# Step schedule of the gated-delta and sliding-window jobs retimed, and two VectorE PSUM copies moved to ScalarE

A Trainium2 kernel in raw Bass, reviewed for correctness before it was run.

## The reference

~~~python
import jax
import jax.numpy as jnp
from jax import lax
import numpy as np
D_MODEL = 2048
BATCH = 1
SEQ = 256
DEPTH = 1
GDN_HEAD_DIM = 128
GDN_HEADS = D_MODEL // GDN_HEAD_DIM
GDN_WIDTH = GDN_HEADS * GDN_HEAD_DIM
CONV_K = 4
CHUNK = 64
SWA_HEAD_DIM = 64
SWA_Q_HEADS = D_MODEL // SWA_HEAD_DIM
SWA_KV_HEADS = SWA_Q_HEADS // 8
SWA_Q_WIDTH = SWA_Q_HEADS * SWA_HEAD_DIM
SWA_KV_WIDTH = SWA_KV_HEADS * SWA_HEAD_DIM
WINDOW = 128
N_BRANCH = 2
D_FF = 4 * D_MODEL
PROJ_SIZES = (3 * GDN_WIDTH, GDN_WIDTH, GDN_HEADS, GDN_HEADS, SWA_Q_WIDTH, SWA_KV_WIDTH, SWA_KV_WIDTH, N_BRANCH * D_MODEL)
D_IN = 3 * GDN_WIDTH + GDN_WIDTH + 2 * GDN_HEADS + SWA_Q_WIDTH + 2 * SWA_KV_WIDTH + N_BRANCH * D_MODEL
NORM_EPS = 1e-6
kernel_name = "hybrid_gdn_swa_gated_parallel_trunk"
def rms_norm(x, gain):
    xf = x.astype(jnp.float32)
    y = xf * lax.rsqrt(jnp.mean(xf * xf, axis=-1, keepdims=True) + NORM_EPS)
    return (y * gain.astype(jnp.float32)).astype(x.dtype)
def l2_normalize(x):
    xf = x.astype(jnp.float32)
    return xf * lax.rsqrt(jnp.sum(xf * xf, axis=-1, keepdims=True) + NORM_EPS)
def causal_depthwise_conv(x, w):
    return lax.conv_general_dilated(
        x, w[:, None, :].astype(x.dtype), window_strides=(1,), padding=[(w.shape[0] - 1, 0)],
        dimension_numbers=("NWC", "WIO", "NWC"), feature_group_count=x.shape[-1])
def alibi_slopes(n_heads):
    return 2.0 ** (-8.0 * jnp.arange(1, n_heads + 1, dtype=jnp.float32) / n_heads)
def gated_delta_rule(q, k, v, g, beta):
    B, T, H, Dk = q.shape
    Dv = v.shape[-1]
    N = T // CHUNK
    f32 = jnp.float32
    def to_chunks(t):
        return t.astype(f32).reshape(B, N, CHUNK, H, -1).transpose(0, 3, 1, 2, 4)
    q = to_chunks(q) * (Dk ** -0.5)
    k = to_chunks(k)
    v = to_chunks(v)
    g = to_chunks(g[..., None])[..., 0]
    beta = to_chunks(beta[..., None])
    decay = jnp.cumsum(g, axis=-1)
    idx = jnp.arange(CHUNK)
    causal = idx[:, None] >= idx[None, :]
    strict = idx[:, None] > idx[None, :]
    gamma = jnp.exp(jnp.where(causal, decay[..., :, None] - decay[..., None, :], -jnp.inf))
    k_beta = k * beta
    a_low = jnp.where(strict, jnp.einsum("bhnid,bhnjd->bhnij", k_beta, k) * gamma, 0.0)
    rhs = jnp.concatenate([v * beta, k_beta * jnp.exp(decay)[..., None]], axis=-1)
    sol = lax.linalg.triangular_solve(a_low + jnp.eye(CHUNK, dtype=f32), rhs,
                                      left_side=True, lower=True, unit_diagonal=True)
    u, w = sol[..., :Dv], sol[..., Dv:]
    qk = jnp.einsum("bhnid,bhnjd->bhnij", q, k) * gamma
    q_dec = q * jnp.exp(decay)[..., None]
    k_dec = k * jnp.exp(decay[..., -1:] - decay)[..., None]
    chunk_decay = jnp.exp(decay[..., -1])
    def step(state, inp):
        qk_n, q_n, w_n, u_n, k_n, d_n = inp
        v_new = u_n - jnp.einsum("bhcd,bhde->bhce", w_n, state)
        o_n = jnp.einsum("bhcd,bhde->bhce", q_n, state) + jnp.einsum("bhij,bhje->bhie", qk_n, v_new)
        state = state * d_n[..., None, None] + jnp.einsum("bhcd,bhce->bhde", k_n, v_new)
        return state, o_n
    xs = tuple(jnp.moveaxis(t, 2, 0) for t in (qk, q_dec, w, u, k_dec, chunk_decay))
    _, o = lax.scan(step, jnp.zeros((B, H, Dk, Dv), f32), xs)
    return o.transpose(1, 0, 3, 2, 4).reshape(B, T, H, Dv)
def gdn_branch(qkv, z, b_logit, a_logit, conv_w, a_log, dt_bias, norm_g):
    B, T, _ = qkv.shape
    f32 = jnp.float32
    qkv_c = jax.nn.silu(causal_depthwise_conv(qkv, conv_w))
    q, k, v = jnp.split(qkv_c, 3, axis=-1)
    def heads(t):
        return t.reshape(B, T, GDN_HEADS, GDN_HEAD_DIM)
    q = l2_normalize(heads(q))
    k = l2_normalize(heads(k))
    beta = jax.nn.sigmoid(b_logit.astype(f32))
    g = -jnp.exp(a_log.astype(f32)) * jax.nn.softplus(a_logit.astype(f32) + dt_bias.astype(f32))
    o = gated_delta_rule(q, k, heads(v), g, beta)
    o = rms_norm(o, norm_g) * jax.nn.silu(heads(z).astype(f32))
    return o.reshape(B, T, GDN_WIDTH).astype(qkv.dtype)
def sliding_window_gqa(q, k, v, sinks):
    B, T, _ = q.shape
    NB = T // WINDOW
    G = SWA_Q_HEADS // SWA_KV_HEADS
    f32 = jnp.float32
    qb = q.reshape(B, NB, WINDOW, SWA_KV_HEADS, G, SWA_HEAD_DIM)
    def band(t):
        tb = t.reshape(B, NB, WINDOW, SWA_KV_HEADS, SWA_HEAD_DIM)
        prev = jnp.pad(tb, ((0, 0), (1, 0), (0, 0), (0, 0), (0, 0)))[:, :-1]
        return jnp.concatenate([prev, tb], axis=2)
    kb, vb = band(k), band(v)
    scores = jnp.einsum("bnqkgd,bnskd->bnkgqs", qb, kb).astype(f32) * (SWA_HEAD_DIM ** -0.5)
    qi = jnp.arange(WINDOW)[:, None]
    sj = jnp.arange(2 * WINDOW)[None, :]
    dist = qi + WINDOW - sj
    in_window = (dist >= 0) & (dist < WINDOW)
    after_start = (jnp.arange(NB)[:, None, None] > 0) | (sj >= WINDOW)[None]
    valid = in_window[None] & after_start
    slopes = alibi_slopes(SWA_Q_HEADS).reshape(SWA_KV_HEADS, G)
    bias = -slopes[:, :, None, None] * dist.astype(f32)
    scores = jnp.where(valid[None, :, None, None], scores + bias, -jnp.inf)
    sink = sinks.astype(f32).reshape(SWA_KV_HEADS, G)[:, :, None, None]
    m = jnp.maximum(scores.max(axis=-1, keepdims=True), sink)
    p = jnp.exp(scores - m)
    probs = (p / (p.sum(axis=-1, keepdims=True) + jnp.exp(sink - m))).astype(v.dtype)
    o = jnp.einsum("bnkgqs,bnskd->bnqkgd", probs, vb)
    return o.reshape(B, T, SWA_Q_WIDTH)
def setup_inputs(seed: int = 0) -> dict:
    key = jax.random.key(seed)
    ks = jax.random.split(key, 16)
    f32 = jnp.float32
    nrm = lambda k, shape, scale: jax.random.normal(k, shape, f32) * scale
    dt = jnp.exp(jax.random.uniform(ks[5], (DEPTH, GDN_HEADS), f32, np.log(1e-3), np.log(1e-1)))
    return {
        "x": jax.random.normal(ks[0], (BATCH, SEQ, D_MODEL), f32),
        "norm1_g": 1.0 + nrm(ks[1], (DEPTH, D_MODEL), 0.02),
        "w_in": nrm(ks[2], (DEPTH, D_MODEL, D_IN), D_MODEL ** -0.5),
        "conv_w": nrm(ks[3], (DEPTH, CONV_K, 3 * GDN_WIDTH), CONV_K ** -0.5),
        "a_log": jnp.log(jax.random.uniform(ks[4], (DEPTH, GDN_HEADS), f32, 1.0, 16.0)),
        "dt_bias": dt + jnp.log(-jnp.expm1(-dt)),
        "gdn_norm_g": 1.0 + nrm(ks[6], (DEPTH, GDN_HEAD_DIM), 0.02),
        "attn_sinks": nrm(ks[7], (DEPTH, SWA_Q_HEADS), 0.5),
        "w_branch_gdn": nrm(ks[8], (DEPTH, GDN_WIDTH, D_MODEL), GDN_WIDTH ** -0.5),
        "w_branch_swa": nrm(ks[9], (DEPTH, SWA_Q_WIDTH, D_MODEL), SWA_Q_WIDTH ** -0.5),
        "w_out": nrm(ks[10], (DEPTH, D_MODEL, D_MODEL), D_MODEL ** -0.5),
        "norm2_g": 1.0 + nrm(ks[11], (DEPTH, D_MODEL), 0.02),
        "w_ff_up": nrm(ks[12], (DEPTH, D_MODEL, D_FF), D_MODEL ** -0.5),
        "w_ff_down": nrm(ks[13], (DEPTH, D_FF, D_MODEL), D_FF ** -0.5),
        "final_norm_g": 1.0 + nrm(ks[14], (D_MODEL,), 0.02),
    }
def reference(x, norm1_g, w_in, conv_w, a_log, dt_bias, gdn_norm_g, attn_sinks, w_branch_gdn,
              w_branch_swa, w_out, norm2_g, w_ff_up, w_ff_down, final_norm_g):
    split_points = [int(s) for s in np.cumsum(PROJ_SIZES)[:-1]]
    for l in range(DEPTH):
        h = rms_norm(x, norm1_g[l])
        proj = h @ w_in[l]
        qkv_g, z, b_logit, a_logit, q_s, k_s, v_s, gate_logits = jnp.split(proj, split_points, axis=-1)
        y_gdn = gdn_branch(qkv_g, z, b_logit, a_logit, conv_w[l], a_log[l], dt_bias[l],
                           gdn_norm_g[l]) @ w_branch_gdn[l]
        y_swa = sliding_window_gqa(q_s, k_s, v_s, attn_sinks[l]) @ w_branch_swa[l]
        gates = jax.nn.sigmoid(gate_logits.astype(jnp.float32)).astype(x.dtype)
        g_gdn, g_swa = jnp.split(gates, N_BRANCH, axis=-1)
        x = x + (g_gdn * y_gdn + g_swa * y_swa) @ w_out[l]
        h = rms_norm(x, norm2_g[l])
        x = x + jnp.square(jax.nn.relu(h @ w_ff_up[l])) @ w_ff_down[l]
    return rms_norm(x, final_norm_g)
_drawn_inputs = setup_inputs
def setup_inputs(seed=0):
    import zlib
    import numpy as np
    out = dict(_drawn_inputs(seed))
    spreads = {}
    factors = {'norm1_g': 4.347,
     'gdn_norm_g': 8.0,
     'attn_sinks': 142.203,
     'norm2_g': 12.745,
     'final_norm_g': 21.416}
    for name, (base, spread) in spreads.items():
        noise = np.random.default_rng([zlib.crc32(name.encode()), seed]).standard_normal(out[name].shape)
        drawn = base * np.exp(spread * noise) if base else spread * noise
        out[name] = jnp.asarray(drawn.astype(out[name].dtype))
    for name, factor in factors.items():
        out[name] = (out[name] * factor).astype(out[name].dtype)
    return out
~~~

## The kernel before

This version passed the check below.

Parts that the change does not touch are left out, as marked.

~~~python
from contextlib import ExitStack
import concourse.bass as bass
from concourse import mybir
import numpy as np
ALU = mybir.AluOpType
ACT = mybir.ActivationFunctionType
F32 = mybir.dt.float32
F32R = mybir.dt.float32r
AX_X = mybir.AxisListType.X
P = 128
T = 256
NT = T // P
D = 2048
KT = D // P
DFF = 4 * D
NB = 512
HG = 4
NG = 4
C = 64
NCH = T // C
U = NT * HG
HQ = 8
CK = 2
CPO = KT // CK
RING = 4
AHEAD = 3
EPS = 1e-6
NEG = -3.0e38
LEVELS = 5
OUT_SWA = 4 * NG
OUT_MIX1 = OUT_SWA + 5
OUT_MIX2 = OUT_MIX1 + 8
OUT_WO = OUT_MIX2 + 8
OUT_FF = OUT_WO + 4
FF_UP, FF_DOWN = 8, 4
CH_FF = OUT_FF * CPO
CH_HALF = FF_UP * CPO + FF_DOWN * 2 * CPO
N_CHUNKS = CH_FF + 2 * CH_HALF
G, BETA, BHALF, K_OUT, Q_OUT, K_DEC, DCOL, CHDEC0, CHDEC1 = range(9)
M_AT, M_X, M_U, M_V, M_B0, M_B1, M_KQ = range(7)
ITEM_K, ITEM_Q, ITEM_V, ITEM_Z = range(4)
FRONT = {ITEM_K: 0, ITEM_Q: 1, ITEM_V: 25, ITEM_Z: 37}
BANK = {ITEM_K: 0, ITEM_Q: 2, ITEM_V: 2, ITEM_Z: 2}
TAPS = {ITEM_K: (0, 1, 2), ITEM_Q: (3, 5, 7), ITEM_V: (26, 28, 31)}
TANH = {ITEM_K: 3, ITEM_Q: 9, ITEM_V: 32}
SILU = {ITEM_K: 4, ITEM_Q: 10, ITEM_V: 33}
BACK = {ITEM_K: 9, ITEM_Q: 15, ITEM_V: 34}
NORM = {ITEM_K: 13, ITEM_Q: 19}
ROWS, TK, TQ, KKQ, INV, QTM, OT = 11, 15, 21, 22, 25, 40, 63
P1, P2, P3 = (40, 45, 50, 55), (42, 47, 52, 57), (44, 49, 54, None)
SCORE = tuple(4 + 8 * s // 3 for s in range(8))
PTURN = tuple(h + 4 for h in SCORE)
PV = tuple(h + 7 for h in SCORE)
def hybrid_trunk(nc, x, weights, w_ba, colp_d, rowp_d, masks_d, dist_d, fgain_d, out):
    with ExitStack() as ctx:
        def sb(name, shape, dt=F32, where=ctx):
            return where.enter_context(nc.sbuf_tensor(name, shape, dt))
        def sem(name):
            return ctx.enter_context(nc.semaphore(name))
        raw = sb("raw", [P, RING, CK * NB])
        w_hi = sb("w_hi", [P, RING, CK * NB], F32R)
        w_lo = sb("w_lo", [P, RING, CK * NB], F32R)
        hT_hi = sb("hT_hi", [P, KT, T], F32R)
        hT_lo = sb("hT_lo", [P, KT, T], F32R)
# ... lines 65 to 75 left out
        with ExitStack() as mixers:
            og_hi = sb("og_hi", [P, KT, T], F32R, mixers)
            og_lo = sb("og_lo", [P, KT, T], F32R, mixers)
            with ExitStack() as gdn:
# ... lines 80 to 88 left out
                S = sb("S", [P, HG, P], where=gdn)
# ... lines 90 to 117 left out
        acc = ctx.enter_context(nc.psum_tensor("acc", [P, 2, NT, NB], F32))
        J = ctx.enter_context(nc.psum_tensor("J", [P, 4, NB], F32))
# ... lines 120 to 128 left out
        RH = mats[:, M_B0].rearrange("p u c -> p (u c)")
        VO = mats[:, M_V].rearrange("p u c -> p (u c)")
# ... lines 131 to 142 left out
        def wide(a, n):
            return a.unsqueeze(2).broadcast_to([a.shape[0], a.shape[1], n])
        def over(a, n):
            return a.unsqueeze(1).broadcast_to([a.shape[0], n, a.shape[1]])
        step_begun = sem("step_begun")
        params_in, x_in, x_back, raw_in = sem("params_in"), [sem(f"x_in{i}") for i in range(4)], [sem(f"x_back{i}") for i in range(4)], [sem(f"raw_in{i}") for i in range(RING)]
        hi_ready, lo_ready, chunk_used = sem("hi_ready"), sem("lo_ready"), sem("chunk_used")
        ssq_x, sum_link, sum_ready, half_ready, r_x, nat_a, nat_d = (
            sem(n) for n in ("ssq_x", "sum_link", "sum_ready", "half_ready", "r_x", "nat_a", "nat_d"))
        turn_T, turn_hi, turn_lo = sem("turn_T"), sem("turn_hi"), sem("turn_lo")
        wba_ready, ba_done, ba_link, ba_act = (sem(n) for n in ("wba_ready", "ba_done", "ba_link", "ba_act"))
        g_ready, decay_done, sc_ready = sem("g_ready"), sem("decay_done"), sem("sc_ready")
        rawg_a, rawg_d, par_ready = sem("rawg_a"), sem("rawg_d"), sem("par_ready")
        front_T, conv_0, conv_tap, tanh_done, silu_done, back_T = (
            sem(n) for n in ("front_T", "conv_0", "conv_tap", "tanh_done", "silu_done", "back_T"))
        vb_done, nsq_done, nssq_done, nr_link, nr_done, norm_done = (
            sem(n) for n in ("vb_done", "nsq_done", "nssq_done", "nr_link", "nr_done", "norm_done"))
        qk_T, kq_a, kq_d = sem("qk_T"), sem("kq_a"), sem("kq_d")
        rows_rhs, rows_done, arg_done, exp_done, mask_done = (
            sem(n) for n in ("rows_rhs", "rows_done", "arg_done", "exp_done", "mask_done"))
        kkq_done, at_ready, x0_link, xu_link, x0_ready, u0_ready, bt_ready, vpass, vcopy, zpass, inv_done = (
            sem(n) for n in ("kkq_done", "at_ready", "x0_link", "xu_link", "x0_ready", "u0_ready", "bt_ready", "vpass", "vcopy", "zpass", "inv_done"))
        qt_done, qt_copied, kdec_done = sem("qt_done"), sem("qt_copied"), sem("kdec_done")
        s_ready, p1_done, rh_done, p2_done, vo_done, o_done, p3_done = (
            sem(n) for n in ("s_ready", "p1_done", "rh_done", "p2_done", "vo_done", "o_done", "p3_done"))
        osq_done, ossq_done, or_done, on_done, o_T, og_f, og_hi_done, og_lo_done = (
            sem(n) for n in ("osq_done", "ossq_done", "or_done", "on_done", "o_T", "og_f", "og_hi_done", "og_lo_done"))
        kv_a, kv_d, kv_T, kT_done, sq_a, sq_d = (sem(n) for n in ("kv_a", "kv_d", "kv_T", "kT_done", "sq_a", "sq_d"))
        dist_in, qfix_done, fix_done, q_T, qT_a, qT_d = (
            sem(n) for n in ("dist_in", "qfix_done", "fix_done", "q_T", "qT_a", "qT_d"))
        score_done, bias_done, max_link, negm_done, exps_done = (
            sem(n) for n in ("score_done", "bias_done", "max_link", "negm_done", "exps_done"))
        p_T, pT_copied, pv_done, l_link, oS_done = (sem(n) for n in ("p_T", "pT_copied", "pv_done", "l_link", "oS_done"))
        oS_T, os_hi_done, os_lo_done = sem("oS_T"), sem("os_hi_done"), sem("os_lo_done")
        gate_done, merged, merge_link = sem("gate_done"), sem("merged"), sem("merge_link")
# ... lines 178 to 182 left out
        def _(sp):
            for i in range(4):
                sp.dma_start(xres[:, :, i * NB:(i + 1) * NB], x[:, :, i * NB:(i + 1) * NB]).then_inc(x_in[i], 16)
            for dst, src in ((masks, masks_d), (colp, colp_d), (rowp, rowp_d)):
                sp.dma_start(dst[:], src).then_inc(params_in, 16)
            sp.dma_start(w_ba_sb, w_ba).then_inc(params_in, 16)
            for i in range(RING):
# ... lines 190 to 208 left out
        def _(pe):
            mm, tr = nc.tensor.matmul, nc.tensor.transpose
            def output(c0, par, aT_hi, aT_lo, free, jobs=None, nch=CPO, h0=0, before=None):
                for c in range(nch):
                    if before:
# ... lines 214 to 256 left out
            def gdn_step(h, g):
                for n in range(4):
                    if h == FRONT[n]:
                        pe.wait_ge(rawg_a, 4 * g + (n + 1))
                        if n == ITEM_K:
                            pe.wait_ge(og_f, 2 * g + 2)
# ... lines 263 to 267 left out
                for n in (ITEM_K, ITEM_Q, ITEM_V):
                    if h == BACK[n]:
# ... lines 270 to 276 left out
                        ins.then_inc(back_T, 1)
                if h == TK or h == TQ:
                    n = 0 if h == TK else 1
                    pe.wait_ge(norm_done, 2 * g + (n + 1))
                    src = qn if n else kn
                    for t in range(NT):
                        for m in range(HG):
                            ins = tr(J[:, 2 * n + t, m * P:(m + 1) * P], src[:, t, m * P:(m + 1) * P], ident)
                    ins.then_inc(qk_T, 1)
                if h == ROWS:
                    pe.wait_ge(rows_rhs, 2 * g + 2)
                    pe.wait_ge(conv_tap, 9 * g + 6)
                    mm(J[:, 2], chunk_ones, mat(M_B0), start=True, stop=True)
                    mm(J[:, 3], chunk_ones, mat(M_B1), start=True, stop=True).then_inc(rows_done, 1)
                if h == KKQ:
                    pe.wait_ge(kq_a, 2 * g + 2)
                    pe.wait_ge(kq_d, g + 1)
                    pe.sem_inc(step_begun, 1)
                    for bank in range(2):
                        for u in range(U):
                            t, hd = divmod(u, HG)
                            for ck in range(2):
                                c = 2 * t + ck
                                kc = kq[:, hd, c * P + ck * C:c * P + ck * C + C]
                                qc = kq[:, hd, c * P + (1 - ck) * C:c * P + (1 - ck) * C + C]
                                ins = mm(J[ck * C:ck * C + C, 2 + bank, u * C:(u + 1) * C], kc,
                                         qc if bank else kc, start=True, stop=True)
                    ins.then_inc(kkq_done, 1)
                def per_chunk(bank, lhs, rhs, done):
# ... lines 306 to 332 left out
                for c in range(NCH):
# ... lines 334 to 343 left out
                    if h == P2[c]:
# ... lines 345 to 350 left out
                        ins.then_inc(p2_done, 1)
                    if h == P3[c]:
                        pe.wait_ge(vo_done, NCH * g + (c + 1))
                        if c == 0:
                            pe.wait_ge(kdec_done, g + 1)
                        for hd in range(HG):
                            ins = mm(J[:, 2, hd * P:(hd + 1) * P], kn[kr, t, hd * P:(hd + 1) * P],
                                     VO[kr, hd * P:(hd + 1) * P], start=True, stop=True)
                        ins.then_inc(p3_done, 1)
                if h == OT:
                    pe.wait_ge(on_done, g + 1)
                    turn_group(qn, 0, o_T)
            def swa_step(h, j):
                if h == 2:
                    pe.wait_ge(qfix_done, j + 1)
                    pe.wait_ge(fix_done, j + 1)
                    turn_group(qfix, 0, q_T)
                for s in range(HQ):
                    r = slice((s % 2) * C, (s % 2) * C + C)
                    pb = s % 2
                    if h == SCORE[s]:
                        if s == 0:
                            pe.wait_ge(qT_a, j + 1)
                            pe.wait_ge(qT_d, j + 1)
                            pe.wait_ge(fix_done, j + 1)
                        if s >= 2:
# ... lines 377 to 412 left out
                    gall = sc[:, G].rearrange("p t h -> p (t h)")
                    for i, lhs in enumerate((tri, chunk_ones, tri_swap)):
                        mm(J[:, 1, i * 32:(i + 1) * 32], lhs, gall, start=True, stop=True)
                    mm(J[:, 1, 96:160], ones, sc[:, CHDEC0:CHDEC1 + 1].rearrange("p c t h -> p (c t h)"),
                       start=True, stop=True).then_inc(decay_done, 1)
            def nat_block(k):
                def ready(i):
                    pe.wait_ge(nat_a, 4 * k + i + 1)
                    pe.wait_ge(nat_d, 4 * k + i + 1)
                return ready
            def window(w, jobs):
                for n in range(4):
                    free = [] if isinstance(w, int) and n < 2 else [(rawg_a, 4 * w + (n - 1)), (rawg_d, 4 * w + (n - 1))]
                    turned = turning(0, nat1, nat_block(0)) if isinstance(w, int) and n == 0 else None
                    output(w * (4 * CPO) + n * CPO, n % 2, hT_hi, hT_lo, free, jobs, h0=16 * n, before=turned)
            pe.wait_ge(params_in, 64)
            window(0, decay_step)
            with pe.Fori(1, NG) as w:
                window(w, lambda h: gdn_step(h, w - 1))
            def kv_step(h):
                gdn_step(h, NG - 1)
                if h == 66:
                    pe.wait_ge(kv_a, 1)
                    pe.wait_ge(kv_d, 1)
                    for m in range(4):
                        for t in range(NT):
                            ins = tr(J[:, 2 + m // 2, (m % 2) * T + t * P:(m % 2) * T + (t + 1) * P],
                                     kdup[:, t, m * P:(m + 1) * P], ident)
                    ins.then_inc(kv_T, 1)
            free5 = [[(rawg_a, 15), (rawg_d, 15)], [(rawg_a, 16), (rawg_d, 16)], [(kv_a, 1), (kv_d, 1)],
                     [(sq_a, 1), (sq_d, 1)], [(sq_a, 2), (sq_d, 2)]]
            for n in range(5):
                output((OUT_SWA + n) * CPO, n % 2, hT_hi, hT_lo, free5[n], kv_step, h0=16 * n)
            pe.wait_ge(og_hi_done, 2 * NG)
            pe.wait_ge(og_lo_done, 2 * NG)
            pe.wait_ge(kT_done, 1)
            pe.wait_ge(sq_a, 3)
            pe.wait_ge(sq_d, 3)
            def mix1(j):
                c0 = j * (2 * CPO) + OUT_MIX1 * CPO
                output(c0, 1, hT_hi, hT_lo, [(gate_done, j)], lambda h: swa_step(h, j), h0=0)
                output(c0 + CPO, 0, og_hi, og_lo, [(sq_a, 4), (sq_d, 4), (merged, j)], lambda h: swa_step(h, j), h0=16)
            mix1(0)
            with pe.Fori(1, 4) as j:
# ... lines 457 to 461 left out
            for i in range(4):
                turned = turning(1, xres, lambda b: pe.wait_ge(merged, 5 + b)) if i == 0 else None
                output((OUT_WO + i) * CPO, 1 - i % 2, og_hi, og_lo, [(x_added, i - 1)] if i >= 2 else [(gate_done, 8)],
                       before=turned)
            def up_out(p, c0, prev, free, before=None):
                def job(h):
                    if prev is not None and h == 2:
# ... lines 469 to 495 left out
        def _(act):
            A = nc.scalar.activation
            def split(q, k):
# ... lines 499 to 502 left out
                if not isinstance(q, int) or RING * q + k > RING - 1:
                    act.wait_ge(chunk_used, RING * q + (k - RING + 1))
                A(w_hi[:, slot], raw[:, slot], ACT.Copy).then_inc(hi_ready, 1)
            def output(q0, jobs, epilogue, nch=CPO, h0=0, turned=None):
                for c in range(nch):
                    split(q0, c + AHEAD)
# ... lines 509 to 514 left out
            def turn(k, i):
# ... lines 516 to 524 left out
                ins.then_inc(turn_hi, 1)
            def squares(i, dst):
                w = slice(i * NB, (i + 1) * NB)
                for t in range(NT):
                    ins = A(dst[:, t, w], xres[:, t, w], ACT.Square, accum_out=part[:, t, i:i + 1])
                ins.then_inc(ssq_x, 1)
            def norm_rows(k, dst):
                act.wait_ge(r_x, k + 1)
                for i in range(4):
                    w = slice(i * NB, (i + 1) * NB)
                    A(dst[:, 0, w], xres[:, 0, w], ACT.Copy, scale=stat[:, 2:3]).then_inc(nat_a, 1)
            def gdn_step(h, g):
                if h == FRONT[ITEM_Z]:
# ... lines 538 to 542 left out
                for n in (ITEM_K, ITEM_Q, ITEM_V):
                    if h == FRONT[n]:
                        act.wait_ge(front_T, 4 * g + (n + 1))
                        if n == ITEM_K:
                            act.wait_ge(par_ready, g + 1)
                        else:
                            if n == ITEM_V:
# ... lines 550 to 559 left out
                for n, dst, dst3 in ((ITEM_K, kn, kn3), (ITEM_Q, qn, qn3)):
                    if h == BACK[n]:
                        act.wait_ge(back_T, 3 * g + (n + 1))
                        for u in range(U):
                            ins = A(dst3[:, u], J[:, BANK[n] + u // HG, (u % HG) * P:(u % HG + 1) * P], ACT.Square,
                                    accum_out=rg[:, 0 if n == ITEM_K else 1, u:u + 1])
                        ins.then_inc(nsq_done, 1)
                    if h == NORM[n]:
                        act.wait_ge(nr_done, 2 * g + (n + 1))
                        for u in range(U):
                            ins = A(dst3[:, u], J[:, BANK[n] + u // HG, (u % HG) * P:(u % HG + 1) * P], ACT.Copy,
                                    scale=rg[:, n, u:u + 1])
                        ins.then_inc(norm_done, 1)
                if h == TK:
                    act.wait_ge(qk_T, 2 * g + 1)
                    dst = kq[:, :, 0:T].rearrange("p h (a c) -> p h a c", a=4)[:, :, 0:4:3]
                    A(dst, J[:, 0].rearrange("p (h a c) -> p h a c", h=HG, a=2), ACT.Copy).then_inc(kq_a, 1)
                if h == TQ:
                    act.wait_ge(qk_T, 2 * g + 2)
                    for t in range(NT):
                        ins = A(kq[:, :, t * T + C:t * T + C + P], J[:, 2 + t].rearrange("p (h t) -> p h t", h=HG), ACT.Copy)
                    ins.then_inc(kq_a, 1)
                if h == ROWS:
                    act.wait_ge(arg_done, g + 1)
                    A(mat(M_X), mat(M_X), ACT.Exp)
                    A(mat(M_U), mat(M_U), ACT.Exp, scale=-1.0)
                    A(mat(M_B0), J[:, 3].rearrange("p (u c) -> p u c", u=U), ACT.Copy).then_inc(exp_done, 1)
                for lv in range(LEVELS):
                    if h == INV + 3 * lv:
                        act.wait_ge(vpass, LEVELS * g + (lv + 1))
                        A(mat(M_V), J[:, 0].rearrange("p (u c) -> p u c", u=U), ACT.Copy).then_inc(vcopy, 1)
                if h == QTM:
                    act.wait_ge(qt_done, g + 1)
# ... lines 593 to 596 left out
                for c in range(NCH):
                    if h == P2[c]:
                        act.wait_ge(p2_done, NCH * g + (c + 1))
                        A(VO, J[:, 1], ACT.Copy).then_inc(vo_done, 1)
                for t in range(NT):
                    if h == P2[2 * t + 1] + 1:
                        act.wait_ge(o_done, NCH * g + (2 * t + 2))
                        for u in range(t * HG, (t + 1) * HG):
                            ins = A(cT2[:, u * P:(u + 1) * P], qn3[:, u], ACT.Square, accum_out=rg[:, 2, u:u + 1])
                        ins.then_inc(osq_done, 1)
                if h == OT:
                    for b in range(2):
                        act.wait_ge(og_f, 2 * g + (3 + b))
                        A(og_hi[:, bass.ds(g * HG + 2 * b, 2), :], cT[:, 2 * b:2 * b + 2], ACT.Copy).then_inc(og_hi_done, 1)
            def swa_step(h, j):
                if h == 0:
                    act.wait_ge(sq_d, 4)
                    act.wait_ge(sq_a, 4)
                    A(qfix[:], xres[:, :, bass.ds(j * NB, NB)], ACT.Copy).then_inc(qfix_done, 1)
                if h == 2:
                    act.wait_ge(q_T, j + 1)
                    A(qTs[:, 0:2], J[:, 0].rearrange("p (a t) -> p a t", a=2), ACT.Copy).then_inc(qT_a, 1)
                for s in range(HQ):
                    pb = s % 2
                    if h == SCORE[s]:
                        act.wait_ge(negm_done, HQ * j + (s + 1))
                        if s >= 2:
                            act.wait_ge(p_T, HQ * j + (s - 1))
                        A(prob[:, pb, 0:P], sbuf_s[:, pb, 0:P], ACT.Exp, bias=negm[:, s, 0:1], accum_out=lsum[:, s, 0:1])
                        A(prob[:, pb, P:3 * P], sbuf_s[:, pb, P:3 * P], ACT.Exp, bias=negm[:, s, 1:2],
                          accum_out=lsum[:, s, 1:2])
                        A(esink[:, s], negm[:, s], ACT.Exp, bias=slf[:, 1, s:s + 1]).then_inc(exps_done, 1)
                    if h == PTURN[s]:
                        act.wait_ge(p_T, HQ * j + (s + 1))
                        A(probT[:, pb], J[:, 2, 0:3 * P], ACT.Copy).then_inc(pT_copied, 1)
                if h == 31:
                    act.wait_ge(oS_T, j + 1)
# ... lines 634 to 647 left out
            def decay_step(h):
                if h == 12:
                    A(wba_hi[:], w_ba_sb, ACT.Copy).then_inc(wba_ready, 1)
                if h == 18:
                    act.wait_ge(ba_link, 1)
# ... lines 653 to 660 left out
                if h == 32:
                    act.wait_ge(decay_done, 1)
                    fl = lambda k: sc[:, k].rearrange("p t h -> p (t h)")
                    A(fl(K_OUT), J[:, 1, 0:32], ACT.Exp)
                    A(fl(DCOL), J[:, 1, 0:32], ACT.Copy)
                    A(fl(Q_OUT), J[:, 1, 64:96], ACT.Exp)
                    A(sc[:, CHDEC0:CHDEC1 + 1].rearrange("p c t h -> p (c t h)"), J[:, 1, 96:160], ACT.Exp).then_inc(ba_act, 1)
                    act.wait_ge(ba_link, 6)
                    A(fl(K_DEC), fl(K_DEC), ACT.Exp).then_inc(ba_act, 1)
            def read(q_end, ops):
                def f():
                    act.wait_ge(chunk_used, RING * q_end)
                    ops()
                return f
            def window(q0, jobs):
                for n in range(4):
                    def ops(n=n):
                        A(rawg[:, n, 0], acc[:, n % 2, 0], ACT.Copy).then_inc(rawg_a, 1)
                    output(q0 + n * (CPO // RING), jobs, read(q0 + (n + 1) * (CPO // RING), ops), h0=16 * n,
                           turned=0 if isinstance(q0, int) and n == 0 else None)
            window(0, decay_step)
            with act.Fori(1, NG) as w:
                window(w * CPO, lambda h: gdn_step(h, w - 1))
            def kv_step(h):
                gdn_step(h, NG - 1)
                if h == 66:
                    act.wait_ge(kv_T, 1)
                    for b in range(2):
                        ins = A(kT[:, 2 * b:2 * b + 2], J[:, 2 + b].rearrange("p (a t) -> p a t", a=2), ACT.Copy)
                    ins.then_inc(kT_done, 1)
            for n in range(5):
                def ops(n=n):
                    if n == 0:
                        act.wait_ge(front_T, 4 * NG - 3)
                        A(kdup[:, 0].rearrange("p (k d c) -> p k d c", k=4, d=2),
                          acc[:, 0, 0, 0:T].rearrange("p (k c) -> p k c", k=4).unsqueeze(2).broadcast_to([P, 4, 2, C]), ACT.Copy)
                        A(vs[:, 0], acc[:, 0, 0, T:2 * T], ACT.Copy).then_inc(kv_a, 1)
                    else:
                        A(xres[:, 0, (n - 1) * NB:n * NB], acc[:, n % 2, 0], ACT.Copy, scale=0.125).then_inc(sq_a, 1)
                q = (OUT_SWA + n) * (CPO // RING)
                output(q, kv_step, read(q + CPO // RING, ops), h0=16 * n)
            def gate(par, k):
                def ops():
                    if not isinstance(k, int) or k > 0:
                        act.wait_ge(merged, k)
# ... lines 706 to 737 left out
            def relu(p, par, k, skip):
                def ops():
                    if not skip:
                        act.wait_ge(up_T, k)
# ... lines 742 to 771 left out
        def _(dve):
            V = nc.vector
            tt, ts, stt = V.tensor_tensor, V.tensor_scalar, V.scalar_tensor_tensor
            def split(q, k):
# ... lines 776 to 779 left out
                tt(w_lo[:, slot], raw[:, slot], w_hi[:, slot].bitcast(F32), ALU.subtract).then_inc(lo_ready, 1)
            def output(q0, jobs, epilogue, nch=CPO, h0=0, turned=None):
                for c in range(nch):
                    split(q0, c + AHEAD)
# ... lines 784 to 798 left out
            def gdn_step(h, g):
                if h == 0:
                    dve.wait_ge(sc_ready, 1)
                    dve.wait_ge(ba_act, 6)
                    V.tensor_copy(scg[:].rearrange("p k t h -> p (k t) h"),
                                  sc[:].rearrange("p k t h -> p (k t) h")[:, :, bass.ds(g * HG, HG)])
                    V.tensor_copy(cwg[:], conv_w[:, :, bass.ds(g * HG, HG), :]).then_inc(par_ready, 1)
                if h == FRONT[ITEM_Z] + 1:
                    dve.wait_ge(tanh_done, 4 * g + 4)
# ... lines 808 to 816 left out
                for n in (ITEM_K, ITEM_Q, ITEM_V):
# ... lines 818 to 829 left out
                    if h == SILU[n]:
                        dve.wait_ge(tanh_done, 4 * g + (n + 1))
                        dst, th = (qnT, vbT) if n == ITEM_Q else (cT[:], zs[:])
                        stt(out=dst, in0=th, scalar=1.0, in1=dst, op0=ALU.add, op1=ALU.mult).then_inc(silu_done, 1)
                if h == BACK[ITEM_V] + 1:
                    dve.wait_ge(back_T, 3 * g + 3)
                    for t in range(NT):
                        ins = tt(vb3[:, t * HG:(t + 1) * HG], J[:, 2 + t].rearrange("p (h e) -> p h e", h=HG),
                                 wide(scu(BHALF)[:, t * HG:(t + 1) * HG], P), ALU.mult)
                    ins.then_inc(vb_done, 1)
                if h == ROWS:
                    dve.wait_ge(rows_done, g + 1)
                    tt(mat(M_V), J[:, 2].rearrange("p (u c) -> p u c", u=U), wide(scu(DCOL), C), ALU.subtract).then_inc(x0_link, 1)
                    dve.wait_ge(x0_link, g + 1)
                    ts(mat(M_X), mat(M_V), 0.0, None, ALU.min)
                    ts(mat(M_U), mat(M_V), 0.0, None, ALU.max).then_inc(arg_done, 1)
                if h == TK:
                    dve.wait_ge(qk_T, 2 * g + 1)
                    dst = kq[:, :, T:2 * T].rearrange("p h (a c) -> p h a c", a=4)[:, :, 0:4:3]
                    V.tensor_copy(dst, J[:, 1].rearrange("p (h a c) -> p h a c", h=HG, a=2)).then_inc(kq_d, 1)
                if h == KKQ:
                    dve.wait_ge(kkq_done, g + 1)
                    dve.wait_ge(mask_done, 5 * g + 5)
                    kk, kqp = (J[:, b].rearrange("p (u c) -> p u c", u=U) for b in (2, 3))
                    tt(mat(M_V), kk, mat(M_V), ALU.mult)
                    tt(mat(M_AT), kk, mat(M_B1), ALU.mult)
                    tt(mat(M_KQ), kqp, mat(M_KQ), ALU.mult).then_inc(at_ready, 1)
                if h == KKQ + 1:
                    dve.wait_ge(at_ready, g + 1)
                    tt(mat(M_U), mat(M_AT), over(nup1, U), ALU.mult).then_inc(u0_ready, 1)
                    dve.wait_ge(u0_ready, 2 * g + 1)
                    tt(mat(M_U), mat(M_U), over(eye64, U), ALU.add).then_inc(u0_ready, 1)
                for lv in range(LEVELS):
                    if h == INV + 3 * lv + 1:
                        dve.wait_ge(zpass, LEVELS * g + (lv + 1))
                        tt(mat(M_X), mat(M_X), J[:, 1].rearrange("p (u c) -> p u c", u=U), ALU.subtract)
# ... lines 866 to 916 left out
                    for b in range(2):
                        dve.wait_ge(og_hi_done, 2 * g + (b + 1))
                        heads = bass.ds(g * HG + 2 * b, 2)
                        tt(og_lo[:, heads, :], cT[:, 2 * b:2 * b + 2], og_hi[:, heads, :].bitcast(F32),
                           ALU.subtract).then_inc(og_lo_done, 1)
            def swa_step(h, j):
                if h == 0:
                    dve.wait_ge(kT_done, 1)
                    dve.wait_ge(kv_d, 1)
                    V.tensor_copy(kfix[:], kT[:, bass.ds(j, 1), :].rearrange("p a t -> p (a t)"))
                    V.tensor_copy(vfix[:], vs[:, :, bass.ds(j * C, C)])
                    V.tensor_copy(slf[:], rowp[:, 64:128].rearrange("p (a n) -> p a n", a=2)[:, :, bass.ds(j * HQ, HQ)]).then_inc(fix_done, 1)
                if h == 2:
                    dve.wait_ge(q_T, j + 1)
                    V.tensor_copy(qTs[:, 2:4], J[:, 1].rearrange("p (a t) -> p a t", a=2)).then_inc(qT_d, 1)
                for s in range(HQ):
                    pb = s % 2
                    if h == SCORE[s]:
                        dve.wait_ge(score_done, HQ * j + (s + 1))
                        if s == 0:
                            dve.wait_ge(fix_done, j + 1)
                            dve.wait_ge(dist_in, 16)
                        if s >= 2:
                            dve.wait_ge(exps_done, HQ * j + (s - 1))
                        stt(out=sbuf_s[:, pb], in0=dist[:], scalar=slf[:, 0, s:s + 1], in1=J[:, pb, 0:3 * P],
# ... lines 942 to 956 left out
                if h == 31:
# ... lines 958 to 961 left out
                    ins.then_inc(os_lo_done, 1)
            def norm_rows(k, dst):
                dve.wait_ge(ssq_x, 4 * k + 4)
                V.tensor_reduce(stat[:, 0:2], part[:], AX_X, ALU.add).then_inc(sum_link, 1)
# ... lines 966 to 970 left out
                for i in range(4):
                    w = slice(i * NB, (i + 1) * NB)
                    ts(dst[:, 1, w], xres[:, 1, w], stat[:, 3:4], None, ALU.mult).then_inc(nat_d, 1)
            norm_rows(0, nat1)
            for k in range(AHEAD):
# ... lines 976 to 980 left out
            def decay_step(h):
# ... lines 982 to 1002 left out
                if h == 32:
                    dve.wait_ge(ba_act, 5)
                    dve.wait_ge(ba_link, 5)
                    tt(flat(K_DEC), J[:, 1, 32:64], flat(DCOL), ALU.subtract).then_inc(ba_link, 1)
                    V.memset(S[:], 0.0).then_inc(og_f, 2)
                    stt(out=flat(K_OUT), in0=flat(K_OUT), scalar=-1.0, in1=flat(BETA), op0=ALU.mult, op1=ALU.mult
                        ).then_inc(sc_ready, 1)
            def read(q_end, ops):
                def f():
                    dve.wait_ge(chunk_used, RING * q_end)
                    ops()
                return f
            def window(q0, jobs):
                for n in range(4):
                    def ops(n=n):
                        V.tensor_copy(rawg[:, n, 1], acc[:, n % 2, 1]).then_inc(rawg_d, 1)
                    output(q0 + n * (CPO // RING), jobs, read(q0 + (n + 1) * (CPO // RING), ops), h0=16 * n,
                           turned=0 if isinstance(q0, int) and n == 0 else None)
            window(0, decay_step)
            with dve.Fori(1, NG) as w:
                window(w * CPO, lambda h: gdn_step(h, w - 1))
            for n in range(5):
                def ops(n=n):
                    if n == 0:
                        dve.wait_ge(front_T, 4 * NG - 3)
                        V.tensor_copy(kdup[:, 1].rearrange("p (k d c) -> p k d c", k=4, d=2),
                                      acc[:, 0, 1, 0:T].rearrange("p (k c) -> p k c", k=4).unsqueeze(2).broadcast_to([P, 4, 2, C]))
                        V.tensor_copy(vs[:, 1], acc[:, 0, 1, T:2 * T]).then_inc(kv_d, 1)
                    else:
                        ts(xres[:, 1, (n - 1) * NB:n * NB], acc[:, n % 2, 1], 0.125, None, ALU.mult).then_inc(sq_d, 1)
                q = (OUT_SWA + n) * (CPO // RING)
                output(q, lambda h: gdn_step(h, NG - 1), read(q + CPO // RING, ops), h0=16 * n)
# ... lines 1035 to 1045 left out
            with dve.Fori(0, 4) as j:
                q = j * 4 + OUT_MIX2 * 2
                def merge():
# ... lines 1049 to 1053 left out
                    dst = xres[:, :, bass.ds(j * NB, NB)]
                    tt(dst, dst, gb[:], ALU.add).then_inc(merged, 1)
                output(q, None, lambda: None)
                output(q + 2, None, read(q + 4, merge))
            for k in range(AHEAD):
                turn(1, k)
            def add_x(col, back=None):
                def make(par):
                    def ops():
                        if back is not None:
                            dve.wait_ge(x_back[back], 16)
# ... lines 1065 to 1078 left out
            def square(p, k):
                def ops():
                    dve.wait_ge(relu_done, k)
                    for t in range(NT):
# ... lines 1083 to 1117 left out
        def _(pool):
# ... lines 1119 to 1125 left out
            def group(g):
                def power(i, wait, value, done):
                    pool.wait_ge(wait, value)
                    tt(rg[:, i], rg[:, i], stat[:, 8:16], ALU.pow).then_inc(done, 1)
                pool.wait_ge(par_ready, g + 1)
                tt(mat(M_B0), wide(scu(G), C), over(tri64, U), ALU.mult).then_inc(rows_rhs, 1)
                tt(mat(M_B1), wide(scu(BETA), C), over(eye64, U), ALU.mult).then_inc(rows_rhs, 1)
# ... lines 1133 to 1147 left out
                for lv in range(1, LEVELS):
# ... lines 1149 to 1151 left out
                    if lv == 1:
                        pool.wait_ge(qk_T, 2 * g + 1)
                        tt(kn3, kn3, wide(scu(K_DEC), P), ALU.mult).then_inc(kdec_done, 1)
                power(2, ossq_done, g + 1, or_done)
# ... lines 1156 to 1185 left out
def kernel(**inputs):
# ... lines 1187 to 1192 left out
    W = 4 * D
# ... lines 1194 to 1220 left out
    rows = [_np.tile(a["dt_bias"][0], 2), _np.tile(a["a_log"][0], 2), slopes, a["attn_sinks"][0]]
    arrays = {
# ... lines 1223 to 1227 left out
        "rowp": _np.tile(_np.concatenate(rows)[None, :], (P, 1)),
        "masks": mask_constants(),
        "dist": distances(),
        "fgain": _np.tile(a["final_norm_g"][None, :], (P, 1)),
# ... lines 1232 to 1234 left out
    ap = {k: nc.dram_tensor(k, v.shape, _mybir.dt.from_np(v.dtype), kind="ExternalInput").ap() for k, v in arrays.items()}
    y = nc.dram_tensor("y", (T, D), F32, kind="ExternalOutput").ap()
# ... lines 1237 to 1240 left out
~~~

## The change

The change takes work off VectorE. ScalarE now evacuates both token halves of each projection output into `rawg`, and both halves of the transposed keys into `kq`, so `rawg_d` and `kq_d` disappear and one semaphore covers each hand-over. The job tables that place recurrence and attention work between weight chunks are shifted by a step or two, giving some producers more time before TensorE needs their results. The values computed are meant to stay the same.

~~~diff
--- before.py
+++ after.py
@@ -38,19 +38,19 @@
 N_CHUNKS = CH_FF + 2 * CH_HALF
 G, BETA, BHALF, K_OUT, Q_OUT, K_DEC, DCOL, CHDEC0, CHDEC1 = range(9)
 M_AT, M_X, M_U, M_V, M_B0, M_B1, M_KQ = range(7)
 ITEM_K, ITEM_Q, ITEM_V, ITEM_Z = range(4)
-FRONT = {ITEM_K: 0, ITEM_Q: 1, ITEM_V: 25, ITEM_Z: 37}
+FRONT = {ITEM_K: 0, ITEM_Q: 1, ITEM_V: 26, ITEM_Z: 38}
 BANK = {ITEM_K: 0, ITEM_Q: 2, ITEM_V: 2, ITEM_Z: 2}
-TAPS = {ITEM_K: (0, 1, 2), ITEM_Q: (3, 5, 7), ITEM_V: (26, 28, 31)}
-TANH = {ITEM_K: 3, ITEM_Q: 9, ITEM_V: 32}
-SILU = {ITEM_K: 4, ITEM_Q: 10, ITEM_V: 33}
-BACK = {ITEM_K: 9, ITEM_Q: 15, ITEM_V: 34}
-NORM = {ITEM_K: 13, ITEM_Q: 19}
-ROWS, TK, TQ, KKQ, INV, QTM, OT = 11, 15, 21, 22, 25, 40, 63
-P1, P2, P3 = (40, 45, 50, 55), (42, 47, 52, 57), (44, 49, 54, None)
-SCORE = tuple(4 + 8 * s // 3 for s in range(8))
-PTURN = tuple(h + 4 for h in SCORE)
+TAPS = {ITEM_K: (0, 1, 2), ITEM_Q: (3, 5, 7), ITEM_V: (27, 29, 32)}
+TANH = {ITEM_K: 3, ITEM_Q: 9, ITEM_V: 33}
+SILU = {ITEM_K: 4, ITEM_Q: 10, ITEM_V: 34}
+BACK = {ITEM_K: 11, ITEM_Q: 17, ITEM_V: 35}
+NORM = {ITEM_K: 14, ITEM_Q: 20}
+ROWS, TK, TQ, KKQ, INV, QTM, OT = 12, 17, 22, 23, 26, 41, 63
+P1, P2, P3 = (41, 46, 50, 55), (43, 48, 52, 57), (45, 50, 54, None)
+SCORE = tuple(5 + 8 * s // 3 for s in range(8))
+PTURN = tuple(h + 5 for h in SCORE)
 PV = tuple(h + 7 for h in SCORE)
 def hybrid_trunk(nc, x, weights, w_ba, colp_d, rowp_d, masks_d, dist_d, fgain_d, out):
     with ExitStack() as ctx:
         def sb(name, shape, dt=F32, where=ctx):
@@ -151,14 +151,14 @@
             sem(n) for n in ("ssq_x", "sum_link", "sum_ready", "half_ready", "r_x", "nat_a", "nat_d"))
         turn_T, turn_hi, turn_lo = sem("turn_T"), sem("turn_hi"), sem("turn_lo")
         wba_ready, ba_done, ba_link, ba_act = (sem(n) for n in ("wba_ready", "ba_done", "ba_link", "ba_act"))
         g_ready, decay_done, sc_ready = sem("g_ready"), sem("decay_done"), sem("sc_ready")
-        rawg_a, rawg_d, par_ready = sem("rawg_a"), sem("rawg_d"), sem("par_ready")
+        rawg_a, par_ready = sem("rawg_a"), sem("par_ready")
         front_T, conv_0, conv_tap, tanh_done, silu_done, back_T = (
             sem(n) for n in ("front_T", "conv_0", "conv_tap", "tanh_done", "silu_done", "back_T"))
         vb_done, nsq_done, nssq_done, nr_link, nr_done, norm_done = (
             sem(n) for n in ("vb_done", "nsq_done", "nssq_done", "nr_link", "nr_done", "norm_done"))
-        qk_T, kq_a, kq_d = sem("qk_T"), sem("kq_a"), sem("kq_d")
+        qk_T, kq_a = sem("qk_T"), sem("kq_a")
         rows_rhs, rows_done, arg_done, exp_done, mask_done = (
             sem(n) for n in ("rows_rhs", "rows_done", "arg_done", "exp_done", "mask_done"))
         kkq_done, at_ready, x0_link, xu_link, x0_ready, u0_ready, bt_ready, vpass, vcopy, zpass, inv_done = (
             sem(n) for n in ("kkq_done", "at_ready", "x0_link", "xu_link", "x0_ready", "u0_ready", "bt_ready", "vpass", "vcopy", "zpass", "inv_done"))
@@ -289,9 +289,8 @@
                     mm(J[:, 2], chunk_ones, mat(M_B0), start=True, stop=True)
                     mm(J[:, 3], chunk_ones, mat(M_B1), start=True, stop=True).then_inc(rows_done, 1)
                 if h == KKQ:
                     pe.wait_ge(kq_a, 2 * g + 2)
-                    pe.wait_ge(kq_d, g + 1)
                     pe.sem_inc(step_begun, 1)
                     for bank in range(2):
                         for u in range(U):
                             t, hd = divmod(u, HG)
@@ -360,9 +359,9 @@
                 if h == OT:
                     pe.wait_ge(on_done, g + 1)
                     turn_group(qn, 0, o_T)
             def swa_step(h, j):
-                if h == 2:
+                if h == 3:
                     pe.wait_ge(qfix_done, j + 1)
                     pe.wait_ge(fix_done, j + 1)
                     turn_group(qfix, 0, q_T)
                 for s in range(HQ):
@@ -421,9 +420,9 @@
                     pe.wait_ge(nat_d, 4 * k + i + 1)
                 return ready
             def window(w, jobs):
                 for n in range(4):
-                    free = [] if isinstance(w, int) and n < 2 else [(rawg_a, 4 * w + (n - 1)), (rawg_d, 4 * w + (n - 1))]
+                    free = [] if isinstance(w, int) and n < 2 else [(rawg_a, 4 * w + (n - 1))]
                     turned = turning(0, nat1, nat_block(0)) if isinstance(w, int) and n == 0 else None
                     output(w * (4 * CPO) + n * CPO, n % 2, hT_hi, hT_lo, free, jobs, h0=16 * n, before=turned)
             pe.wait_ge(params_in, 64)
             window(0, decay_step)
@@ -438,9 +437,9 @@
                         for t in range(NT):
                             ins = tr(J[:, 2 + m // 2, (m % 2) * T + t * P:(m % 2) * T + (t + 1) * P],
                                      kdup[:, t, m * P:(m + 1) * P], ident)
                     ins.then_inc(kv_T, 1)
-            free5 = [[(rawg_a, 15), (rawg_d, 15)], [(rawg_a, 16), (rawg_d, 16)], [(kv_a, 1), (kv_d, 1)],
+            free5 = [[(rawg_a, 15)], [(rawg_a, 16)], [(kv_a, 1), (kv_d, 1)],
                      [(sq_a, 1), (sq_d, 1)], [(sq_a, 2), (sq_d, 2)]]
             for n in range(5):
                 output((OUT_SWA + n) * CPO, n % 2, hT_hi, hT_lo, free5[n], kv_step, h0=16 * n)
             pe.wait_ge(og_hi_done, 2 * NG)
@@ -571,10 +570,12 @@
                                     scale=rg[:, n, u:u + 1])
                         ins.then_inc(norm_done, 1)
                 if h == TK:
                     act.wait_ge(qk_T, 2 * g + 1)
-                    dst = kq[:, :, 0:T].rearrange("p h (a c) -> p h a c", a=4)[:, :, 0:4:3]
-                    A(dst, J[:, 0].rearrange("p (h a c) -> p h a c", h=HG, a=2), ACT.Copy).then_inc(kq_a, 1)
+                    for t in range(NT):
+                        dst = kq[:, :, t * T:(t + 1) * T].rearrange("p h (a c) -> p h a c", a=4)[:, :, 0:4:3]
+                        ins = A(dst, J[:, t].rearrange("p (h a c) -> p h a c", h=HG, a=2), ACT.Copy)
+                    ins.then_inc(kq_a, 1)
                 if h == TQ:
                     act.wait_ge(qk_T, 2 * g + 2)
                     for t in range(NT):
                         ins = A(kq[:, :, t * T + C:t * T + C + P], J[:, 2 + t].rearrange("p (h t) -> p h t", h=HG), ACT.Copy)
@@ -612,9 +613,9 @@
                 if h == 0:
                     act.wait_ge(sq_d, 4)
                     act.wait_ge(sq_a, 4)
                     A(qfix[:], xres[:, :, bass.ds(j * NB, NB)], ACT.Copy).then_inc(qfix_done, 1)
-                if h == 2:
+                if h == 3:
                     act.wait_ge(q_T, j + 1)
                     A(qTs[:, 0:2], J[:, 0].rearrange("p (a t) -> p a t", a=2), ACT.Copy).then_inc(qT_a, 1)
                 for s in range(HQ):
                     pb = s % 2
@@ -674,9 +675,11 @@
                 return f
             def window(q0, jobs):
                 for n in range(4):
                     def ops(n=n):
-                        A(rawg[:, n, 0], acc[:, n % 2, 0], ACT.Copy).then_inc(rawg_a, 1)
+                        for t in range(NT):
+                            ins = A(rawg[:, n, t], acc[:, n % 2, t], ACT.Copy)
+                        ins.then_inc(rawg_a, 1)
                     output(q0 + n * (CPO // RING), jobs, read(q0 + (n + 1) * (CPO // RING), ops), h0=16 * n,
                            turned=0 if isinstance(q0, int) and n == 0 else None)
             window(0, decay_step)
             with act.Fori(1, NG) as w:
@@ -842,12 +845,8 @@
                     tt(mat(M_V), J[:, 2].rearrange("p (u c) -> p u c", u=U), wide(scu(DCOL), C), ALU.subtract).then_inc(x0_link, 1)
                     dve.wait_ge(x0_link, g + 1)
                     ts(mat(M_X), mat(M_V), 0.0, None, ALU.min)
                     ts(mat(M_U), mat(M_V), 0.0, None, ALU.max).then_inc(arg_done, 1)
-                if h == TK:
-                    dve.wait_ge(qk_T, 2 * g + 1)
-                    dst = kq[:, :, T:2 * T].rearrange("p h (a c) -> p h a c", a=4)[:, :, 0:4:3]
-                    V.tensor_copy(dst, J[:, 1].rearrange("p (h a c) -> p h a c", h=HG, a=2)).then_inc(kq_d, 1)
                 if h == KKQ:
                     dve.wait_ge(kkq_done, g + 1)
                     dve.wait_ge(mask_done, 5 * g + 5)
                     kk, kqp = (J[:, b].rearrange("p (u c) -> p u c", u=U) for b in (2, 3))
@@ -925,9 +924,9 @@
                     dve.wait_ge(kv_d, 1)
                     V.tensor_copy(kfix[:], kT[:, bass.ds(j, 1), :].rearrange("p a t -> p (a t)"))
                     V.tensor_copy(vfix[:], vs[:, :, bass.ds(j * C, C)])
                     V.tensor_copy(slf[:], rowp[:, 64:128].rearrange("p (a n) -> p a n", a=2)[:, :, bass.ds(j * HQ, HQ)]).then_inc(fix_done, 1)
-                if h == 2:
+                if h == 3:
                     dve.wait_ge(q_T, j + 1)
                     V.tensor_copy(qTs[:, 2:4], J[:, 1].rearrange("p (a t) -> p a t", a=2)).then_inc(qT_d, 1)
                 for s in range(HQ):
                     pb = s % 2
@@ -1013,11 +1012,9 @@
                     ops()
                 return f
             def window(q0, jobs):
                 for n in range(4):
-                    def ops(n=n):
-                        V.tensor_copy(rawg[:, n, 1], acc[:, n % 2, 1]).then_inc(rawg_d, 1)
-                    output(q0 + n * (CPO // RING), jobs, read(q0 + (n + 1) * (CPO // RING), ops), h0=16 * n,
+                    output(q0 + n * (CPO // RING), jobs, lambda: None, h0=16 * n,
                            turned=0 if isinstance(q0, int) and n == 0 else None)
             window(0, decay_step)
             with dve.Fori(1, NG) as w:
                 window(w * CPO, lambda h: gdn_step(h, w - 1))
~~~

## The check

The check is the build for the chip, then a run in the instruction-level simulator with its race detector on. The run must end, and the outputs must be finite and agree with the reference within bounds. The ways it can end:

A. it passes
B. a data race: two accesses to the same memory (SBUF, PSUM or DRAM) that nothing orders, a PSUM bank conflict among them
C. a semaphore race: a wait that different increments can meet, or an increment or clear that is not ordered with a wait and can change what the wait sees
D. deadlock or hang: instructions wait on each other for ever, whether the build finds the cycle, the simulator stops, or the run times out
E. NaN or inf turns up in an output or on the way
F. wrong values: finite, but they differ from the reference by more than the check allows
G. a read of memory that was never written or still holds another tile's data, or an access out of bounds
H. the build refuses the kernel: no space, an operand or instruction that the hardware rules do not allow, or a check of the builder such as low-precision accumulation
I. the chip stops the program with an error

## The review, before the run

**`rawg` and `acc`.** ScalarE copies `acc[:, n % 2, t]` for both `t` after `read(...)` has waited on `chunk_used`, and increments `rawg_a` once, on the second copy. Each window adds 4.
- TensorE reuses an `acc` pair after `(rawg_a, 4 * w + (n - 1))`. For w=1, n=0 that is 3, the item that last read par 0. `free5` waits 15 and 16 of 16.
- FRONT reads `rawg` after `rawg_a >= 4g+n+1`.
- Item n is overwritten only after output n ends (steps 15, 31, 47, 63). FRONT is at 0, 1, 26 and 38, so each read comes first.

**Lost VectorE ordering.** `rawg_d` also told TensorE how far VectorE had come.
- FRONT K still waits `og_f >= 2g+2`, which VectorE raises at OT or with the `S` memset. BACK waits on VectorE's SiLU result.
- VectorE no longer waits on `chunk_used` at window ends. Its split reads `w_hi`, which ScalarE writes only after waiting on `chunk_used`, so it stays bounded.
- Rewriting `scg` and `cwg` at step 0 follows VectorE's own OT work, which waits `og_hi_done`. That is after TensorE, ScalarE and Pool finished the group.

**`kq`.** For t=1 the slice `kq[:, :, T:2T]`, blocks 0 and 3, is exactly what VectorE wrote. `kq_a` still rises once at TK and once at TQ, so `2 * g + 2` at KKQ covers all four pieces. ScalarE is FIFO and the increment is on the last copy. TensorE's next write to J banks 0 and 1 follows KKQ. Rewriting `kq` in the next group waits on `qk_T`, which follows the old KKQ on TensorE.

**GDN schedule.** TensorE order is unchanged: FK, FQ, BK 11, ROWS 12, BQ and TK 17, TQ 22, KKQ 23, FV and INV 26, BV 35, FZ 38, QTM and P1 41. FV to QTM move uniformly by one.
- ScalarE keeps BACK, ROWS, NORM in that order. The BACK to NORM gap shrinks from 4 steps to 3, and NORM still waits `nr_done`.
- ScalarE enters chunk c only after TensorE has used chunk c-1, so a TensorE wait on a later chunk's job would deadlock. Visible producers are at the same step or earlier: NORM 14 for TK 17, TQ copy 22 for KKQ 23, VO 48 for P3 50, BACK V + 1 = 36 for FZ 38.

**Least trusted: step 50.** `P3[1]` and `P1[2]` now coincide, where they were 49 and 50. TensorE's loop over `c` issues P3 for c=1, then P1 for c=2, which needs the updated `S`. VectorE must therefore handle `p3_done` for c=1 before waiting `p1_done` for c=2. A single loop over `c`, as TensorE has, does that. Separate loops with P1 first, or an update placed at P3+1, would hang. That VectorE code is not shown. ScalarE handles P2 at the same step as TensorE, which suggests the same form.

**SWA.** SCORE is 5,7,10,13,15,18,21,23; PTURN 10,12,15,18,20,23,26,28; PV 12,14,17,20,22,25,28,30.
- PTURN[s-2] now meets SCORE[s] at steps 10, 15, 18 and 23. Both loops run `s` upward, so the turn precedes ScalarE's wait on `p_T`.
- At 12, 20 and 28, PV precedes the next turn. It needs `pT_copied` from two steps earlier.
- `probT[:, pb]` is rewritten after `p_T(s)`, which follows PV of s-2.
- The q turn at 3 precedes SCORE[0] at 5, and the last PV at 30 precedes the step 31 transpose.

**Names, shapes, numerics.** No visible use of `rawg_d` or `kq_d` remains, and FRONT's visible wait never named `rawg_d`. The copies are fp32 `ACT.Copy`, already used for the other halves. No buffer grows. J and `acc` hand-overs keep engines off a shared bank, which the Trainium skill's PSUM page requires.

Chances: A 0.82, B 0.05, C 0.01, D 0.07, E 0.005, F 0.015, G 0.01, H 0.015, I 0.005.

Forecast: A

## The result

The version passed the check.

## Which parts matter

Each of these was run through the same check:

- the change without its part at lines 42 to 155 (from `FRONT = {ITEM_K: 0, ITEM_Q: 1, ITEM_V: 25, ITEM_Z: 37}`) of the kernel before: passed the check
- the change without its part at lines 160 to 293 (from `qk_T, kq_a, kq_d = sem("qk_T"), sem("kq_a"), sem("kq_d")`) of the kernel before: deadlocked ("DeadlockException: Deadlock detected! / simulate(): machine quiescent with 11 timeline(s) still parked — deadlock: /   core 0 I-1067: parked on SemWait { wait: SyncWait { sync_type: semaphore, id: 150, ant_name: Some("kq_d"), wait_mode: sem_ge_reg, wait_value: None, wait_reg: Some("PE_PE___fori_794_i_snap_797") }, receive_overhead_ns: 12 }")

## Why

The version passed. It holds because each move from VectorE to ScalarE took all three parts of the hand-over with it: the copy, the increment and the wait.

**`kq`.** At TK, ScalarE now copies `J[:, t]` for both token tiles. It raises `kq_a` once, on the second copy, and again once at TQ. After group g the count is 2g+2, which is what `pe.wait_ge(kq_a, 2 * g + 2)` asks at KKQ. The same wait also keeps TensorE's later writes away from J banks 0 and 1 until both copies are done.

The run without the part at lines 160 to 293 shows the slip that breaks this. That variant keeps the declaration of `kq_d` and `pe.wait_ge(kq_d, g + 1)`, but VectorE's copy with `.then_inc(kq_d, 1)` is gone. In code order that increment stood at TK (step 17 in the new tables, 15 in the old), and the wait stands at KKQ (step 23 in the new tables).

The first `gdn_step` call comes from the trip w = 1, so g = 0 and the wait asks for 1 from a counter that stays 0. No engine holds this increment back; it no longer exists. The message names `kq_d` and a register-held wait, which fits the trip counter. VectorE's `dve.wait_ge(kkq_done, g + 1)` cannot be met either, because TensorE raises `kkq_done` after the parked wait.

**`rawg` and `acc`.** `rawg_a` rises once per item, on the copy of the second half, four times per window. TensorE takes an `acc` pair back after `(rawg_a, 4 * w + (n - 1))`. For w = 1 and n = 0 that is 3, the last item on pair 0; for n = 3 it is 6, the second item of window 1, on pair 1. `free5` asks 15 and 16, out of 16.

In the kernel before, these same `free` waits also carried `rawg_d`, and so vouched for VectorE's half before the FRONT steps (for K at step 0 this depends on whether the `free` wait precedes that chunk's job, in lines left out). For group g, output 0 of the next window asked 4g+3, which covers K, Q and V. Output 1 asked 4g+4, which covers Z. Now FRONT's own `rawg_a` wait covers both halves. Had the increment sat on the first copy, neither FRONT's wait nor the `free` wait would have covered the second half of the item whose increment it asks for last (not run).

**Step tables.** The run without the part at lines 42 to 155 passed. It keeps the old tables, and an unused `rawg_d`, with the moved copies and the attention q turn at step 3. So the copies do not depend on the new tables, and the full version shows that the new tables hold as well.

Among the places that became tighter are two where jobs now share a step. `P3[1]` and `P1[2]` now share step 50. TensorE's P1 lines are left out; if they stand in its loop over `c`, as those for P2 and P3 do, P3 for c = 1 still precedes P1 for c = 2. In attention, `PTURN[0]` = `SCORE[2]` = 10, and the same pairing occurs at 15, 18 and 23. ScalarE's loop over `s` does the turn first, then `act.wait_ge(p_T, HQ * j + (s - 1))`.

**Not settled.** The table entries were run only as a block. Leaving out the `rawg_d` changes alone was not run. VectorE's handling of `p3_done` is in lines left out, so its order at step 50 is known only through the pass. No run shown measures whether the change saves time.

## On a chip

The Trainium skill's PSUM page says the hardware neither stalls nor arbitrates when two engines touch one bank and quadrant together. The run on a chip therefore rests on the same `rawg_a` and `kq_a` hand-overs holding under real timing. Whether the extra ScalarE copies and the new steps make it faster is not shown by anything above.

## The review in hindsight

The forecast was right. The deciding checks were the counts, "`kq_a` still rises once at TK and once at TQ, so `2 * g + 2` at KKQ covers all four pieces", together with "No visible use of `rawg_d` or `kq_d` remains". The run that kept the `kq_d` wait deadlocked on exactly that semaphore, so a leftover wait was the fault worth excluding.

Step 50 was named as the place deserving least trust. The printed code could not close that doubt; the pass did. The run with the old tables adds that the moved copies do not rest on the new ones.

One statement is firmer than the printed code allows: "a TensorE wait on a later chunk's job would deadlock". ScalarE's split of chunk k waits until chunk k minus 4 is used. For a producer exactly one step later and in the next chunk, the outcome therefore depends on whether TensorE issues a chunk's matmuls before or after that chunk's job, and those lines are left out. This did not affect the forecast, because the review found the visible producers at the same step or earlier.

## What to carry to other kernels

When a copy moves from one engine to another, follow its semaphore by name. When its last increment goes, every wait on the old counter must be replaced by one that covers the moved copy, or be removed where another wait already does; a wait for 1 or more left behind parks for ever on the first trip. When two copies on one in-order engine share one increment, check that it sits on the later copy and that the count per trip still meets every wait. Check retimed step tables separately from moved work, since here each set of tables passed with the same moved copies.
